# A change to a kernel

A Trainium2 kernel in raw Bass. Each change is traced through the code before it is run; then its result is given, and at the end why.

## The inputs

From the reference program:

~~~python
D_MODEL = 1024
BATCH = 1
SEQ = 512
DEPTH = 2
HEAD_DIM = 64
ROPE_THETA = 10000.0
NORM_EPS = 1e-6
BLOCK = 128
A_HEADS = 6
IDX_HEADS = 8
IDX_DIM = 64
TOPK_MAX = 256
B_GROUPS = ((128, 1), (512, 4), (2048, 16))
B_HEADS_PER_GROUP = 4
B_HEADS = B_HEADS_PER_GROUP * len(B_GROUPS)
C_HEADS = 8
C_KV_HEADS = 2
C_WINDOW = 128
N_BRANCHES = 3
D_FF = 4 * D_MODEL
IN_WIDTHS = (A_HEADS * HEAD_DIM, HEAD_DIM, HEAD_DIM,
             IDX_HEADS * IDX_DIM, IDX_DIM, IDX_HEADS,
             B_HEADS * HEAD_DIM, B_HEADS * HEAD_DIM, B_HEADS * HEAD_DIM,
             C_HEADS * HEAD_DIM, C_KV_HEADS * HEAD_DIM, C_KV_HEADS * HEAD_DIM,
             N_BRANCHES * D_MODEL)
IN_WIDTH = sum(IN_WIDTHS)
SB_HEADS = 4
MLA_HEADS = 4
RWKV_HEADS = 8
SB_WIDTH = SB_HEADS * HEAD_DIM
MLA_WIDTH = MLA_HEADS * HEAD_DIM
RWKV_WIDTH = RWKV_HEADS * HEAD_DIM
MIX_WIDTH = SB_WIDTH + MLA_WIDTH + RWKV_WIDTH
MLA_Q_LORA = 192
MLA_KV_LORA = 128
MLA_NOPE_DIM = 64
MLA_ROPE_DIM = 32
def setup_inputs(seed=0):
    out = dict(first_inputs(seed))
    for name, value in second_inputs(seed + 1).items():
        if name != "x":
            out[name + "_2"] = value
    return out
def setup_inputs(seed=0):
    import zlib
    import numpy as np
    out = dict(_drawn_inputs(seed))
    spreads = {}
    factors = {'idx_k_norm': 3.262,
     'sinks': 8.0,
     'mla_q_norm_2': 8.0,
     'mla_kv_norm_2': 8.0,
     'rwkv_w2_2': 3.809,
     'rwkv_a0_2': 6.695,
     'rwkv_gn_g_2': 8.0,
     'rwkv_gn_b_2': 8.0,
     'ffn_conv_b_2': 8.0}
    for name, (base, spread) in spreads.items():
        noise = np.random.default_rng([zlib.crc32(name.encode()), seed]).standard_normal(out[name].shape)
        drawn = base * np.exp(spread * noise) if base else spread * noise
        out[name] = __import__('jax').numpy.asarray(drawn.astype(out[name].dtype))
    for name, factor in factors.items():
        out[name] = (out[name] * factor).astype(out[name].dtype)
    return out
~~~

## The kernel

This version passes the check below. Parts that the changes do not touch are left out, as marked.

~~~python
from contextlib import ExitStack
import numpy as np
import concourse.bass as bass
from concourse import mybir
F32 = mybir.dt.float32
F32R = mybir.dt.float32r
I32 = mybir.dt.int32
ALU = mybir.AluOpType
ACT = mybir.ActivationFunctionType
AX_X = mybir.AxisListType.X
P = 128
L = 512
D = 1024
DC = D // P
TB = L // P
DEPTH = 2
HD = 64
A_HEADS, IDX_HEADS, B_GROUP_HEADS, C_HEADS = 6, 8, 4, 8
# ... lines 19 to 21 left out
NEG = -1.0e30
TAKEN = -3.0e38
ALPHA = float((2 * DEPTH) ** 0.25)
T_IK, T_AQ, T_AK, T_IQ, T_BQ, T_BK, T_CQ, T_CK = 0, 1, 4, 5, 9, 15, 21, 25
N_QK = 27
# ... lines 27 to 40 left out
P1_ATTN, P1_MLP, P1_IK, P1_SINK, P1_FINAL, P1_NSINK = 0, 8, 16, 17, 25, 40
N_P1 = 33
C1_INV, C1_SIGN, C1_ID, C1_ONE, C1_BLK, C1_CAUSAL, C1_WIN, C1_DIL = 0, 1, 2, 130, 258, 386, 514, 770
C1_DIL16 = C1_DIL + 4 * L
# ... lines 45 to 47 left out
QW = NOPE + RD
# ... lines 49 to 70 left out
    def up(self, instruction, by=1):
        instruction.then_inc(self.sem, by)
        self.n += by
        return self.sem, self.base + self.n
class Banks:
    def __init__(self, start=0, count=8):
        self.fills, self.at, self.next, self.count = [start] * 8, {}, 0, count
    def plan(self, name):
        b = self.next
        self.next = (b + 1) % self.count
        self.fills[b] += 1
        self.at[name] = (b, self.fills[b], 0)
    def plan_body(self, names, times):
        at = []
        before = list(self.fills)
# ... lines 86 to 94 left out
def build(nc, d, debug=False, stop=None):
    ctx = ExitStack()
    with ctx:
# ... lines 98 to 102 left out
        def sb(name, shape, dt=F32):
# ... lines 104 to 109 left out
        cst = place("cst", 4096, 4800)
        prm = place("prm", 8896, 200)
        small = place("small", 9096, 64)
        ctx.enter_context(nc.sbuf_tensor("fence", [P, ROOM], F32))
        ps = ctx.enter_context(nc.psum_tensor("ps", [P, 8, L], F32))
# ... lines 115 to 124 left out
        for turn, names in enumerate((SHARED + EVEN, SHARED + ODD)):
            sems = []
            own = [sem(f"{n}_{turn}") for n in ("act_own", "dve_own", "loaded")]
            sets.append((sems, [sem(f"bank{b}_full_{turn}") for b in range(8)], [sem(f"bank{b}_read_{turn}") for b in range(8)],
                         [sem(f"raw{i}_landed_{turn}") for i in range(4)], {n: sem(f"{n}_{turn}") for n in names}, *own))
        stored = sem("stored")
        sems, full, read, landed, S, act_own, dve_own, loaded = sets[0]
        def close_block():
# ... lines 133 to 135 left out
            sems, full, read, landed, S, act_own, dve_own, loaded = sets[1 if sems is sets[0][0] else 0]
# ... lines 137 to 140 left out
        causal = cst[:, C1_CAUSAL:C1_CAUSAL + P]
        u_hi, u_lo = place("u_hi", 9160, DC, L, dt=F32R), place("u_lo", 13256, DC, L, dt=F32R)
        qk = place("qk", 34488, N_QK, L)
# ... lines 144 to 151 left out
        pt = place("pt", 31176, 2, 1536)
        score = place("score", 7176, 3, L)
# ... lines 154 to 167 left out
        def banks_counted(sy):
            for b in range(8):
                sy.sem_inc(read[b], 1)
                sy.sem_inc(full[b], 1)
        def come_ahead(sy):
            for j in range(2):
                sy.sem_inc(landed[j], 16)
        def bank_to_fill(pe, jobs, name, it=None):
            b, n, per = jobs.at[name]
            if per:
                pe.wait_ge(read[b], it * per + (n - 1))
            elif n > 1:
                pe.wait_ge(read[b], n - 1)
            return b
        def bank_filled(eng, jobs, name, it=None):
            b, n, per = jobs.at[name]
            eng.wait_ge(full[b], it * per + n if per else n)
            return b
        def read_of(jobs, name, it=None):
            b, n, per = jobs.at[name]
            return read[b], (it * per + n if per else n)
# ... lines 189 to 219 left out
        def token_inverse(dve, jobs, name, own, roots=1, eps=1e-6):
            b = bank_filled(dve, jobs, name)
            nc.vector.tensor_scalar(token_cols, ps[:, b, 0:2 * TB:2], 1.0 / D, eps, ALU.mult, ALU.add).then_inc(read[b], 1)
            dve.wait_ge(S["root"], roots)
            dve.wait_ge(*own.up(nc.vector.reciprocal(token_cols, token_cols)))
            nc.vector.tensor_copy(flat[:, :, :], token_cols.unsqueeze(2).to_broadcast([P, TB, P])).then_inc(S["spread"], 1)
        def token_turn(pe, last_read=None):
# ... lines 227 to 231 left out
            m.then_inc(S["turned"], 1)
# ... lines 233 to 257 left out
        def norm_apply(dve, gain, r, x, dst=None, lo=False):
# ... lines 259 to 278 left out
        def split_w_hi(act, W, k, count, width=2048):
            raw, hi, lo = W
            nc.scalar.activation(hi[:, k % 2, 0:width], raw[:, k % raw.shape[1], 0:width], ACT.Copy).then_inc(S["w_hi"], 1)
# ... lines 282 to 299 left out
        def dense_tile(pe, jobs, name, W, k, half, first_wait=None, it=None, x=None, first=0):
# ... lines 301 to 304 left out
            for c in range(DC):
                if first_wait is not None:
# ... lines 307 to 317 left out
        def w1_pieces(layer, i):
# ... lines 319 to 321 left out
            if k >= S1_V:
                first = i if i % 2 else i - 1
                to = WA_raw[:, i % 4, :].rearrange("p (k c) -> p k c", c=512)
                rows = slice((i - first) * DC // 2, (i - first + 1) * DC // 2)
# ... lines 326 to 334 left out
        def fetch_next(sy, layer):
            sy.dma_start(prm[:, 0:N_P1], d["prm1"][layer:layer + 1].rearrange("a p c -> p (a c)")).then_inc(S["ahead"], 16)
# ... lines 337 to 351 left out
        def fetch_next2(sy, layer, room):
            sy.wait_ge(S["kept_prm"], 1)
            sy.dma_start(prm[:, 0:N_P2], d["prm2"][layer:layer + 1].rearrange("a p c -> p (a c)")).then_inc(S["ahead"], 16)
# ... lines 355 to 373 left out
        jobs = Banks()
        jobs.plan("sum")
        with nc.Block() as block:
            @block.sync
            def _(sy):
                sy.dma_start(swp[:, 0, :].bitcast(I32), d["pos"]).then_inc(landed[0], 16)
                sy.dma_start(cst[:, 0:C1_ID], d["cst1"][:, 0:C1_ID]).then_inc(landed[0], 16)
                for c in range(DC):
                    sy.dma_start(h[:, c, :], d["x"][c]).then_inc(loaded, 16)
                sy.dma_start(cst[:, C1_ID:C1_CAUSAL], d["cst1"][:, C1_ID:C1_CAUSAL]).then_inc(landed[1], 16)
                fetch_next(sy, 0)
                sy.dma_start(cst[:, C1_CAUSAL:N_C1], d["cst1"][:, C1_CAUSAL:N_C1]).then_inc(landed[2], 16)
# ... lines 386 to 396 left out
            def _(dve, jobs=jobs):
# ... lines 398 to 407 left out
                for dst, quarter in ((sin, 0.0), (cos, 0.25)):
# ... lines 409 to 423 left out
                    nc.vector.tensor_scalar(dst, dst, -3.1415925, None, ALU.max).then_inc(S["rope_arg"], 1)
# ... lines 425 to 428 left out
                nc.vector.tensor_scalar(sin, sin, cst[:, C1_SIGN:C1_SIGN + 1], None, ALU.mult).then_inc(dve_own, 1)
            @block.scalar
            def _(act, jobs=jobs):
                def wave(n, dst):
                    act.wait_ge(S["rope_arg"], n + 1)
                    nc.scalar.activation(dst, dst, ACT.Sin).then_inc(S["rope_sin"], 1)
# ... lines 435 to 443 left out
        for layer in range(DEPTH):
# ... lines 445 to 489 left out
            with nc.Block() as block:
# ... lines 491 to 500 left out
                def _(pe, jobs=jobs):
# ... lines 502 to 513 left out
                    def values(i, s):
                        for kh in range(2):
                            slab_ready(pe, i + kh)
                            w_hi, w_lo = (w.rearrange("p (k c) -> p k c", c=512)[:, :, 0:V_WIDTH[s]]
                                          for w in (WA_hi[:, (i + kh) % 3, :], WA_lo[:, (i + kh) % 4, :]))
                            for tb in range(TB):
                                b = bank_to_fill(pe, jobs, ("v", s, tb)) if kh == 0 else jobs.at["v", s, tb][0]
                                tok = slice(tb, L, TB) if s == 1 else slice(tb * P, (tb + 1) * P)
                                for k in range(DC // 2):
                                    c = kh * DC // 2 + k
                                    m = product3(ps[:, b, 0:V_WIDTH[s]], u_hi[:, c, tok], u_lo[:, c, tok], w_hi[:, k, :], w_lo[:, k, :],
                                                 c == 0, c == DC - 1)
                                if kh == 1:
                                    m.then_inc(full[b], 1)
                                elif (s, tb) == (0, TB - 1):
                                    m.then_inc(S["v_half"], 1)
                                if (s, kh, tb) == (0, 0, 0):
                                    b = bank_to_fill(pe, jobs, "ik_sum")
                                    pe.wait_ge(S["ik_squared"], 1)
                                    nc.tensor.matmul(ps[:, b, :], blk, iksq, start=True, stop=True).then_inc(full[b], 1)
                    def index(b, hp):
                        if b == 1:
                            pe.wait_ge(S["roped"], 1 + TILES.index(T_IQ + hp))
                        for e in range(2):
                            bank = bank_to_fill(pe, jobs, ("index", b, 2 * hp + e))
                            r = slice(HD * e, HD * e + HD)
                            nc.tensor.matmul(ps[:, bank, 0:(b + 1) * P], qk[r, T_IQ + hp, b * P:(b + 1) * P],
                                             qk[r, T_IK, 0:(b + 1) * P], start=True, stop=True).then_inc(full[bank], 1)
# ... lines 542 to 555 left out
                def _(act, jobs=jobs):
                    act.sem_inc(S["w_hi"], AHEAD)
# ... lines 558 to 567 left out
                    def index(b, hp):
                        for e in range(2):
# ... lines 570 to 573 left out
                            nc.scalar.activation(rel[:, e, 0:(b + 1) * P], ps[:, bank, 0:(b + 1) * P], ACT.Relu,
                                                 scale=HD ** -0.5).then_inc(read[bank], 1)
                    for i, k in enumerate(SLABS):
                        if i in VPAIR:
# ... lines 578 to 583 left out
                            for tb in range(TB):
# ... lines 585 to 587 left out
                                else:
# ... lines 589 to 592 left out
                                    nc.scalar.activation(iw[:, tb, :], ps[:, b, at + 3 * HD:at + 3 * HD + IDX_HEADS], ACT.Copy,
                                                         scale=IDX_HEADS ** -0.5).then_inc(read[b], 1)
# ... lines 595 to 617 left out
                def _(dve, jobs=jobs):
# ... lines 619 to 624 left out
                    def rope(i, t, src, done):
                        dve.wait_ge(S["swapped"], 4 * (i + 1))
                        nc.vector.tensor_tensor(qk[:, t, :], src, cos, ALU.mult).then_inc(*done[:2])
                        dve.wait_ge(*own.up(nc.vector.tensor_tensor(halves[:, i % 2, :], halves[:, i % 2, :], sin, ALU.mult)))
                        dve.wait_ge(done[0], done[2])
                        if t in SHARED_TILE:
                            lower, upper = slice(0, HD), slice(HD, P)
                            for to, row, frm in ((SHARED_TILE[t], upper, upper), (SHARED_TILE[t], lower, upper), (t, upper, lower)):
                                dve.wait_ge(*own.up(nc.vector.tensor_tensor(qk[row, to, :], qk[frm, t, :], halves[frm, i % 2, :],
# ... lines 634 to 642 left out
                    def index(b, hp):
                        w = (b + 1) * P
                        for e in range(2):
# ... lines 646 to 651 left out
                            if hd == 0:
                                nc.vector.tensor_scalar(score[:, b - 1, 0:w], rel[:, e, 0:w], iw[:, b, hd:hd + 1], None,
                                                        ALU.mult).then_inc(S["iscored"], 1)
                            else:
                                dve.wait_ge(S["iscored"], i)
                                nc.vector.scalar_tensor_tensor(score[:, b - 1, 0:w], rel[:, e, 0:w], iw[:, b, hd:hd + 1],
                                                               score[:, b - 1, 0:w], ALU.mult, ALU.add).then_inc(S["iscored"], 1)
                        if hp == IDX_HEADS // 2 - 1:
                            dve.wait_ge(S["iscored"], IDX_HEADS * b)
                            dve.wait_ge(*own.up(nc.vector.tensor_tensor(score[:, b - 1, b * P:w], score[:, b - 1, b * P:w],
                                                                        causal, ALU.add)))
                    def topk():
                        for b in range(1, TB):
                            row = score[:, b - 1, 0:(b + 1) * P]
                            for _ in range(TOPK // 8):
                                yield b
                                dve.wait_ge(*own.up(nc.vector.max(out=small[:, 32:40], in_=row)))
                                dve.wait_ge(*own.up(nc.vector.match_replace(out=row, in_to_replace=small[:, 32:40],
                                                                            in_values=row, imm_value=TAKEN)))
                            dve.wait_ge(*own.up(nc.vector.tensor_scalar(row, row, TAKEN / 2, NEG, ALU.is_gt, ALU.mult)))
# ... lines 672 to 675 left out
                    nc.vector.tensor_scalar(rstd, ps[:, b, :], 1.0 / HD, 1e-6, ALU.mult, ALU.add).then_inc(read[b], 1)
                    dve.wait_ge(S["root"], 1)
                    dve.wait_ge(*own.up(nc.vector.reciprocal(rstd, rstd)))
                    nc.vector.scalar_tensor_tensor(ikn[0:HD], ikn[0:HD], prm[0:HD, P1_IK:P1_IK + 1], rstd[0:HD], ALU.mult, ALU.mult)\
# ... lines 680 to 683 left out
                    for n, t in enumerate(TILES):
                        if n < 2:
                            continue
# ... lines 687 to 689 left out
                        for _ in range(2 + n % 2):
                            if row is not None and n - 1 >= INDEX_AT[row * IDX_HEADS // 2 - 1]:
                                row = next(picks, None)
                    while row is not None:
                        row = next(picks, None)
            close_block()
            b_units = [("B", j, r) for r in range(TB) for j in range(B_GROUP_HEADS // 2)]
            c_units = [("C", j, b) for b in range(TB) for j in range(C_HEADS // 2)]
            a_units = [("A", j, b) for b in range(TB) for j in range(A_HEADS // 2)]
            units = []
            for i, unit in enumerate(b_units):
                units += [unit, *c_units[2 * i:2 * i + 2], *a_units[3 * i // 2:3 * (i + 1) // 2]]
            def unit_width(unit):
                br, hd, b = unit
                return 6 * P if br == "B" else min(b + 1, 2) * P if br == "C" else (b + 1) * P
            def steps():
                for k in range(len(units) + 5):
                    yield [k - lag if 0 <= k - lag < len(units) else None for lag in (0, 1, 3, 4, 5)]
            FIRST = 1024
            BY_DVE = [k for k, unit in enumerate(units) if unit[0] == "B" or k >= len(units) - 2]
            SHARED = [k for k in BY_DVE if units[k][0] == "B"]
            def heads_of_dve(k):
                return 0 if k not in BY_DVE else 1 if k in SHARED else 2
            def heads_of_pool(k):
                return 2 - heads_of_dve(k)
            def turned(k):
# ... lines 716 to 731 stand in the diff
            def half(hd):
                return slice(HD * (hd % 2), HD * (hd % 2) + HD)
            def exps(k):
                return sc[k % 4], unit_width(units[k])
            def per_unit(at, k):
                return small[:, at + 2 * (k % 4):at + 2 * (k % 4) + 2]
            MIN_AT, DEN_AT, INV_AT, SINK_AT, PART_AT = 0, 8, 16, 24, 32
            def turn_done(eng, jobs, k):
                bank, n, _ = jobs.at["pt", k, len(turned(k)) - 1]
                eng.wait_ge(full[bank], n)
            with nc.Block() as block:
                @block.sync
                def _(sy, jobs=jobs):
                    last_b = max(k for k, unit in enumerate(units) if unit[0] == "B")
                    for e in range(2):
                        bank, n, _ = jobs.at["logits", last_b, 1, e]
                        sy.wait_ge(full[bank], n)
                    fetch_ahead(sy, WC[0], d["w1"], S1_MERGE, SLOT)
                @block.tensor
                def _(pe, jobs=jobs):
                    def logits(k):
# ... lines 753 to 758 stand in the diff
                                if br == "A":
                                    nc.tensor.matmul(ps[:, bank, 0:w], qk[r, T_AQ + j, b * P:(b + 1) * P],
                                                     qk[r, T_AK, 0:w], start=True, stop=True).then_inc(full[bank], 1)
                                elif br == "C":
# ... lines 763 to 778 stand in the diff
                        for part, cs in enumerate(turned(k)):
                            last, mine = cs[-1] // n, heads_of_dve(k)
                            if mine:
                                pe.wait_ge(S["scaled_dve"], sum(map(heads_of_dve, range(k))) + min(last + 1, mine))
                            if last >= mine:
                                pe.wait_ge(S["scaled"], sum(map(heads_of_pool, range(k))) + last + 1 - mine)
                            bank = bank_to_fill(pe, jobs, ("pt", k, part))
                            for c in cs:
                                out, src = ps[:, bank, (c % 4) * P:(c % 4 + 1) * P], x[:, c // n, c % n * P:(c % n + 1) * P]
                                m = nc.tensor.transpose(out, src, ident)
                            m.then_inc(full[bank], 1)
                    def values(k):
                        br, j, b = units[k]
                        n = unit_width(units[k]) // P
                        for part in range(len(turned(k))):
                            pe.wait_ge(*read_of(jobs, ("pt", k, part)))
                        bank = bank_to_fill(pe, jobs, ("o", k))
                        for c in range(n):
                            for e in range(2):
                                hd = 2 * j + e
                                if br == "A":
                                    v = av[:, c, :]
                                elif br == "C":
                                    v = cv[:, b + 1 - n + c, hd // 4 * HD:(hd // 4 + 1) * HD]
                                elif c < 4:
                                    v = bv[:, c, hd * HD:(hd + 1) * HD]
                                else:
                                    v = bv[:, b, (4 * (c - 3) + hd) * HD:(4 * (c - 3) + hd + 1) * HD]
# ... lines 807 to 819 stand in the diff
                        b, m, _ = jobs.at["o", k - 2]
                        eng.wait_ge(full[b], m)
                    cs = turned(k)[part]
                    return bank, pt[:, k % 2, cs[0] * P:(cs[-1] + 1) * P], ps[:, bank, 0:len(cs) * P]
                def pt_by_dve(k):
                    return units[k][0] == "B"
                @block.scalar
                def _(act, jobs=jobs):
                    for s0, s1, s2, s3, s4 in steps():
                        if s1 is not None:
                            k = s1
                            x, w = exps(k)
                            act.wait_ge(S["row_min"], k + 1)
                            if units[k][0] == "C":
                                nc.scalar.activation(per_unit(SINK_AT, k), per_unit(SINK_AT, k), ACT.Exp)
                            for e in range(2):
                                nc.scalar.activation(x[:, e, 0:w], x[:, e, 0:w], ACT.Exp, bias=per_unit(MIN_AT, k)[:, e:e + 1],
                                                     scale=-1.0, accum_out=per_unit(DEN_AT, k)[:, e:e + 1]).then_inc(S["exped"], 1)
                        if s4 is not None:
                            k = s4
                            bank = bank_filled(act, jobs, ("o", k))
                            tile, cols = o_place(units[k])
                            nc.scalar.activation(o_hi[:, tile, cols], ps[:, bank, 0:P], ACT.Copy).then_inc(S["o_kept"], 1)
                        if s2 == len(units) - 4:
                            act.wait_ge(S["ahead"], 32)
                            nc.scalar.activation(WC[1][:, 0, 0:FIRST], WC[0][:, 0, 0:FIRST], ACT.Copy).then_inc(S["first_hi"], 1)
                        if s2 is not None and not pt_by_dve(s2):
                            for part in range(len(turned(s2))):
                                bank, dst, src = pt_copy(act, jobs, s2, part)
                                nc.scalar.activation(dst, src, ACT.Copy).then_inc(read[bank], 1)
                @block.gpsimd
                def _(pool, jobs=jobs):
                    for k in range(len(units)):
                        x, w = exps(k)
                        if not heads_of_pool(k):
                            continue
                        pool.wait_ge(S["den_ready"], k + 1)
                        for e in range(heads_of_dve(k), 2):
                            nc.gpsimd.tensor_scalar(x[:, e, 0:w], x[:, e, 0:w], per_unit(INV_AT, k)[:, e:e + 1], None, ALU.mult)\
                              .then_inc(S["scaled"], 1)
                @block.vector
                def _(dve, jobs=jobs):
# ... lines 862 to 904 stand in the diff
                            tile, cols = o_place(units[k])
# ... lines 906 to 915 stand in the diff
                            dve.wait_ge(S["exped"], 2 * (k + 1))
                            if units[k][0] == "C":
                                dve.wait_ge(*own.up(nc.vector.tensor_tensor(den, den, per_unit(SINK_AT, k), ALU.add)))
                            nc.vector.reciprocal(per_unit(INV_AT, k), den).then_inc(S["den_ready"], 1)
                            if k in BY_DVE:
                                x, w = exps(k)
                                dve.wait_ge(S["den_ready"], k + 1)
                                for e in range(heads_of_dve(k)):
                                    nc.vector.tensor_scalar(x[:, e, 0:w], x[:, e, 0:w], per_unit(INV_AT, k)[:, e:e + 1], None, ALU.mult)\
                                      .then_inc(S["scaled_dve"], 1)
                            if k == len(units) - 1:
                                dve.wait_ge(S["first_hi"], 1)
                                nc.vector.tensor_tensor(WC[2][:, 0, 0:FIRST], WC[0][:, 0, 0:FIRST], WC[1][:, 0, 0:FIRST].bitcast(F32),
                                                        ALU.subtract)
            close_block()
            m_hi, m_lo = place("m_hi", 26568, DC, L, dt=F32R), place("m_lo", 30664, DC, L, dt=F32R)
            gate, gtmp = place("gate", 34760, 3, L), place("gtmp", 36296, 3, L)
            BR = {0: (0, 3), 1: (3, 2), 2: (5, 4)}
            jobs = Banks(start=1)
            jobs.plan_body([(w, q, j) for q in range(2) for w in ("gate", "branch") for j in range(3)], DC // 2)
            for n in range(DC):
                jobs.plan(("wo", n))
            jobs.plan("sum")
            N_C = N_MERGE + N_WO
# ... lines 940 to 942 left out
            with nc.Block() as block:
# ... lines 944 to 1032 left out
                def _(dve, jobs=jobs):
                    dve.sem_inc(S["gated"], 1)
                    dve.sem_inc(S["m_lo"], 1)
# ... lines 1036 to 1065 left out
                    for n in range(DC):
# ... lines 1067 to 1069 left out
                        dve.sem_inc(S["h_ready"], 1)
# ... lines 1071 to 1090 left out
            with nc.Block() as block:
                @block.sync
                def _(sy, jobs=jobs):
# ... lines 1094 to 1097 left out
                    sy.sem_inc(S["slab_used"], 1)
# ... lines 1099 to 1108 left out
                    else:
                        for c in (slice(0, C1_ID), slice(C2_CAUSAL, C2_SIN)):
                            sy.dma_start(cst[:, c], d["cst2"][:, c]).then_inc(loaded, 16)
                        for to, frm in ((slice(0, 96), slice(0, 96)), (slice(96, P), slice(64, 96))):
                            sy.dma_start(cst[to, C2_SIN:N_C2], d["cst2"][frm, C2_SIN:N_C2]).then_inc(loaded, 16)
# ... lines 1114 to 1126 left out
                            dense_tile(pe, jobs, ("up", t), WF, t // 2, t % 2, it=hf)
# ... lines 1128 to 1174 left out
                def _(act, jobs=jobs):
                    act.sem_inc(S["w_hi"], AHEAD)
# ... lines 1177 to 1204 left out
                def _(pool):
                    pool.sem_inc(S["w_lo"], AHEAD)
# ... lines 1207 to 1213 left out
                    if layer == DEPTH - 1:
# ... lines 1215 to 1220 left out
                        nc.gpsimd.tensor_copy(i4[HD:P, :, 0, :], i4[HD:P, :, 1, :]).then_inc(S["k_ready"], 1)
# ... lines 1222 to 1224 left out
                def _(dve, jobs=jobs):
                    dve.sem_inc(S["hid_sq"], 2)
# ... lines 1227 to 1232 left out
                    for hf in range(2):
                        for t in range(HF):
# ... lines 1235 to 1241 left out
                            dve.sem_inc(S["hid_sq"], 1)
# ... lines 1243 to 1245 left out
                        for n in range(DC):
                            b = bank_filled(dve, jobs, ("down", n), hf)
                            nc.vector.tensor_tensor(h[:, n, :], h[:, n, :], ps[:, b, :], ALU.add).then_inc(read[b], 1)
                            if hf == 1:
                                dve.wait_ge(*read_of(jobs, ("down", n), hf))
                                dve.sem_inc(S["h_ready"], 1)
# ... lines 1252 to 1274 left out
        before = place("before", 15304, PAIRS, L)[:, :, :]
# ... lines 1276 to 1286 left out
        for layer in range(DEPTH):
# ... lines 1288 to 1317 left out
            with nc.Block() as block:
# ... lines 1319 to 1394 left out
                def _(act, jobs=jobs):
# ... lines 1396 to 1402 left out
                    act.sem_inc(S["w_hi"], AHEAD)
                    for c in range(DC):
                        act.wait_ge(S["normed"], c + 1)
                        for dst, done in ((u_hi, "u_hi"), (h, "ln_out")):
                            nc.scalar.activation(dst[:, c, :], h[:, c, :], ACT.Identity,
                                                 bias=small[:, NORM_SHIFT + c:NORM_SHIFT + c + 1]).then_inc(S[done], 1)
                            act.wait_ge(S["u_hi"], c + 1)
                    act.wait_ge(S["prm_ready"], 1)
                    for n, t in enumerate(TILES):
                        b = bank_filled(act, jobs, ("t", t))
                        if t < T2_RW:
                            dst = [sbqk[:, 0, :], sbqk[:, 1, :], sbqk[:, 2, :], sbqk[:, 3, :], cq[:, 0, :], cq[:, 1, :],
                                   ckv][t]
                            nc.scalar.activation(dst, ps[:, b, :], ACT.Copy).then_inc(read[b], 1)
# ... lines 1417 to 1429 left out
                        for at, dst, src in ((T2_CQ, msq[:, 0, :], cq[:, 0, :]), (T2_CQ + 1, msq[0:64, 1, :], cq[0:64, 1, :]),
                                             (T2_CKV, msq[:, 2, :], ckv)):
                            if t == at:
                                act.wait_ge(*read_of(jobs, ("t", t)))
                                nc.scalar.activation(dst, src, ACT.Square).then_inc(S["mla_squared"], 1)
# ... lines 1435 to 1557 left out
            ROW_MIN, ROW_DEN, ROW_INV = 0, 8, 16
# ... lines 1559 to 1574 left out
            with nc.Block() as block:
                @block.tensor
                def _(pe, jobs=jobs):
                    for what, a in STEPS:
# ... lines 1579 to 1601 left out
                        if what == "O":
                            pe.wait_ge(S["sb_weight"], 2 * a + 2)
                            b = bank_to_fill(pe, jobs, ("O", a))
                            for c in range(TB):
                                for e in range(2):
                                    hd = 2 * a + e
                                    i = nc.tensor.matmul(ps[half(hd), b, c * P:L], sbv[:, c, hd * HD:(hd + 1) * HD],
                                                         zs[e][:, zcols(c)], start=(c == 0), stop=(c == TB - 1),
                                                         skip_group_check=True)
# ... lines 1611 to 1660 left out
                def _(act, jobs=jobs):
                    own = Signal(act_own)
                    for what, a in STEPS:
                        if what == "A":
# ... lines 1665 to 1670 left out
                            nc.scalar.activation(sp[a % 2], sp[a % 2], ACT.Exp, scale=-1.0).then_inc(S["sb_exp"], 1)
# ... lines 1672 to 1677 left out
                        if what == "Q":
                            t = QUARTER[a]
                            act.wait_ge(S["scanned"], PAIRS)
                            nc.scalar.activation(grow[a], since[:, :, t], ACT.Exp, scale=-DECAY).then_inc(S["first_exp"], 1)
                            nc.scalar.activation(before[:, :, t], before[:, :, t], ACT.Exp, scale=DECAY).then_inc(S["first_exp"], 1)
# ... lines 1683 to 1690 left out
                        if what == "K":
                            b = bank_filled(act, jobs, ("K", a))
                            nc.scalar.activation(mk[0:HD, 2 * a, :], ps[0:HD, b, :], ACT.Copy)
                            nc.scalar.activation(mk[0:HD, 2 * a + 1, :], ps[HD:P, b, :], ACT.Copy).then_inc(read[b], 1)
# ... lines 1695 to 1698 left out
                        if what == "E":
                            for e in range(2):
                                act.wait_ge(*read_of(jobs, ("G", a, e)))
                                nc.scalar.activation(logits_of(a, e), logits_of(a, e), ACT.Exp, bias=per_pair(ROW_MIN, a)[:, e:e + 1],
                                                     scale=-1.0, accum_out=per_pair(ROW_DEN, a)[:, e:e + 1]).then_inc(S["exped"], 1)
# ... lines 1704 to 1739 left out
                def _(dve, jobs=jobs):
# ... lines 1741 to 1743 left out
                    for what, a in STEPS:
                        if what == "Z":
# ... lines 1746 to 1748 left out
                            for e in range(2):
                                for g in ZGROUPS:
                                    b = bank_filled(dve, jobs, ("z", 2 * a + e, g))
                                    x = zs[e][:, zgroup(g)]
                                    nc.vector.tensor_scalar(x, ps[:, b, 0:x.shape[1]], HD ** -0.5, None, ALU.mult).then_inc(read[b], 1)
# ... lines 1754 to 1778 left out
                        if what == "G":
                            w = unit(a)[2]
                            for e in range(2):
# ... lines 1782 to 1785 left out
                                nc.vector.tensor_tensor_reduce(out=logits_of(a, e), in0=ps[:, b, 0:w],
                                                               in1=cst[:, C2_CAUSAL + L - w:C2_CAUSAL + L],
                                                               scale=-(QW ** -0.5), scalar=-NEG, op0=ALU.add, op1=ALU.min,
                                                               accum_out=per_pair(ROW_MIN, a)[:, e:e + 1]).then_inc(read[b], 1)
# ... lines 1790 to 1834 left out
            def mask(c):
# ... lines 1836 to 1849 left out
            AFTER = {"p2": ("ip2", ALU.add), "mt": ("q2", ALU.subtract), "m2": ("im2", ALU.add)}
# ... lines 1851 to 1931 left out
            def front_pe(pe, jobs, g, what):
                b = bank_to_fill(pe, jobs, (what, g))
                src = dict(a=alpha, b=beta, k=rk, r=rr, v=rv)
# ... lines 1935 to 1946 left out
            def front_dve(dve, jobs, g, what):
# ... lines 1948 to 1950 left out
                src = blocks(ps[:, b, :])
# ... lines 1952 to 2078 left out
            with nc.Block() as block:
# ... lines 2080 to 2085 left out
                def _(pe, jobs=jobs):
                    for what in FRONT:
                        front_pe(pe, jobs, 0, what)
                    for g in range(NR + 1):
                        for s in range(len(SOLVE)):
                            if g < NR:
                                for res, lhs, rhs, _ in SOLVE[s]:
# ... lines 2093 to 2095 left out
                                    for j in range(2 * PAIRS):
                                        at = slice(j * CH, (j + 1) * CH)
                                        for r in ROWS:
                                            m = nc.tensor.matmul(ps[r, b, at], T(lhs, g)[r, at], T(rhs, g)[r, at],
                                                                 start=(j == 0), stop=(j == 2 * PAIRS - 1),
                                                                 skip_group_check=True)
# ... lines 2102 to 2111 left out
                def _(act, jobs=jobs):
# ... lines 2113 to 2121 left out
                    for g in range(NR + 1):
                        for s in range(len(SOLVE)):
# ... lines 2124 to 2128 left out
                            if g > 0:
                                what, c = CHAIN[s], 2 * (g - 1) + s // 4
                                if what in "rx":
                                    b = bank_filled(act, jobs, (what, c))
                                    nc.scalar.activation(rbuf if what == "r" else xbuf, ps[:, b, 0:PAIRS * CH], ACT.Copy,
                                                         scale=-1.0 if what == "r" else 1.0).then_inc(read[b], 1)
# ... lines 2135 to 2160 left out
                def _(dve, jobs=jobs):
# ... lines 2162 to 2172 left out
                    for g in range(NR + 1):
                        for s in range(len(SOLVE)):
                            if g < NR:
                                for res, _, _, who in SOLVE[s]:
                                    if who != "act":
                                        b = bank_filled(dve, jobs, (res, g))
                                        dst = inv[g % 2] if res == "inv" else T(res, g)
# ... lines 2180 to 2184 left out
                                for res, *_ in SOLVE[s]:
                                    if res in AFTER:
                                        dst, op = AFTER[res]
# ... lines 2188 to 2322 left out
            with nc.Block() as block:
# ... lines 2324 to 2398 left out
                            dense_tile(pe, jobs, ("up", j), W2, j, 1, it=it)
# ... lines 2400 to 2403 left out
                        dense_tile(pe, jobs, ("up", f"t{j}"), W2, j, 1)
# ... lines 2405 to 2440 left out
                def _(act, jobs=jobs):
                    act.sem_inc(S["gelu"], 1)
                    for k in range(4):
                        act.wait_ge(landed[k], 16)
                        src = W2[0][:, k, :] if k < 2 else WO_raw[:, k, :]
# ... lines 2446 to 2456 left out
                    def pair(conv, up, k, it, j, landings, m=-1):
                        b = bank_filled(act, jobs, conv, it)
                        act.wait_ge(S["gelu"], k + 1)
                        nc.scalar.activation(cv2, ps[:, b, :], ACT.Identity, bias=col(P2_CB, k),
                                             scale=col(P2_CW + 2 * FF2, k)).then_inc(S["mixed"], 1)
# ... lines 2462 to 2525 left out
                def _(dve, jobs=jobs):
                    own = Signal(dve_own)
                    def wo_lo(k):
                        src = W2[0][:, k, :] if k < 2 else WO_raw[:, k, :]
# ... lines 2530 to 2637 left out
def _first_weights(w_in, w_a, w_b, w_c, w_o, w_up, w_down):
    o = W_OFF
    r = lambda name, n, at=0: list(range(o[name] + at, o[name] + at + n))
    qk = (r("ik", 64) * 2 + r("aq", 384) + r("ak", 64) * 2 + r("iq", 512) + r("bq", 768) + r("bk", 768) + r("cq", 512)
# ... lines 2642 to 2648 left out
        cut = lambda w, c0: w[:, c0 + n * P:c0 + (n + 1) * P].reshape(-1, P, P).transpose(1, 0, 2).reshape(P, -1)
# ... lines 2650 to 2653 left out
    for half in range(2):
# ... lines 2655 to 2660 left out
def _first_constants():
# ... lines 2662 to 2671 left out
    s2 = np.arange(2 * P)[None] - P
# ... lines 2673 to 2726 left out
def layout(x):
# ... lines 2728 to 2735 left out
    prm = np.zeros((DEPTH, P, N_P1), np.float32)
    for l in range(DEPTH):
        prm[l, :, P1_ATTN:P1_ATTN + 8] = _columns(f("attn_norm")[l])
        prm[l, :, P1_MLP:P1_MLP + 8] = _columns(f("mlp_norm")[l])
        prm[l, :, P1_IK] = np.tile(f("idx_k_norm")[l], 2)
# ... lines 2741 to 2747 left out
    prm = np.zeros((DEPTH, P, N_P2), np.float32)
# ... lines 2749 to 2772 left out
~~~

## The check

Each version is built for the chip and then run in the instruction-level simulator with its race detector on. The run must end, and the outputs must be finite and agree with the reference within bounds. A version can fail by a data race, a semaphore race, a deadlock, NaN or inf, wrong values, a read of memory that it has not written, or a refusal by the build. The simulator fills memory that was never written with NaN and refuses most reads of bytes that still belong to an earlier tile.

## Change 1, to the kernel above

~~~diff
--- before.py
+++ after.py
@@ -716,16 +716,20 @@
                 n = 2 * unit_width(units[k]) // P
                 return [range(at, min(at + 4, n)) for at in range(0, n, 4)]
             jobs = Banks()
-            for s0, s1, s2, s3, s4 in steps():
-                if s0 is not None:
-                    for part in range(2 if units[s0][0] == "B" else 1):
+            def products():
+                for n, (s0, s1, s2, s3, s4) in enumerate(steps()):
+                    kinds = (("logits", s0), ("turn", s2), ("values", s3))
+                    yield from (x for x in (kinds if n % 2 == 0 else kinds[::-1]) if x[1] is not None)
+            for what, k in products():
+                if what == "logits":
+                    for part in range(2 if units[k][0] == "B" else 1):
                         for e in range(2):
-                            jobs.plan(("logits", s0, part, e))
-                if s2 is not None:
-                    for part in range(len(turned(s2))):
-                        jobs.plan(("pt", s2, part))
-                if s3 is not None:
-                    jobs.plan(("o", s3))
+                            jobs.plan(("logits", k, part, e))
+                if what == "turn":
+                    for part in range(len(turned(k))):
+                        jobs.plan(("pt", k, part))
+                if what == "values":
+                    jobs.plan(("o", k))
             def o_place(unit):
                 br, j, b = unit
                 return {"A": 0, "B": 3, "C": 5}[br] + j, (slice(b, L, TB) if br == "B" else slice(b * P, (b + 1) * P))
@@ -753,6 +757,17 @@
                         br, j, b = units[k]
                         w = unit_width(units[k])
                         for part in range(2 if br == "B" else 1):
+                            if part == 1:
+                                banks = [bank_to_fill(pe, jobs, ("logits", k, part, e)) for e in range(2)]
+                                rows = slice(b, L, TB)
+                                for g in (1, 2):
+                                    for e, bank in enumerate(banks):
+                                        m = nc.tensor.matmul(ps[:, bank, (g - 1) * P:g * P], qk[half(e), T_BQ + 2 * g + j, rows],
+                                                             qk[half(e), T_BK + 2 * g + j, rows], start=(g == 1), stop=(g == 2),
+                                                             skip_group_check=True)
+                                        if g == 2:
+                                            m.then_inc(full[bank], 1)
+                                continue
                             for e in range(2):
                                 bank = bank_to_fill(pe, jobs, ("logits", k, part, e))
                                 r = half(e)
@@ -763,16 +778,9 @@
                                     nc.tensor.matmul(ps[:, bank, 0:w], qk[r, T_CQ + j, b * P:(b + 1) * P],
                                                      qk[r, T_CK + j // 2, (b + 1) * P - w:(b + 1) * P],
                                                      start=True, stop=True).then_inc(full[bank], 1)
-                                elif part == 0:
+                                else:
                                     nc.tensor.matmul(ps[:, bank, :], qk[r, T_BQ + j, b:L:TB], qk[r, T_BK + j, :],
                                                      start=True, stop=True).then_inc(full[bank], 1)
-                                else:
-                                    for g in (1, 2):
-                                        rows = slice(b, L, TB)
-                                        m = nc.tensor.matmul(ps[:, bank, (g - 1) * P:g * P], qk[r, T_BQ + 2 * g + j, rows],
-                                                             qk[r, T_BK + 2 * g + j, rows], start=(g == 1), stop=(g == 2),
-                                                             skip_group_check=True)
-                                    m.then_inc(full[bank], 1)
                     def turn(k):
                         x, w = exps(k)
                         n = w // P
@@ -807,13 +815,13 @@
                                 m = nc.tensor.matmul(ps[half(e), bank, 0:P], v, pt[:, k % 2, (e * n + c) * P:(e * n + c + 1) * P],
                                                      start=(c == 0), stop=(c == n - 1), skip_group_check=True)
                         m.then_inc(full[bank], 1)
-                    for s0, s1, s2, s3, s4 in steps():
-                        if s0 is not None:
-                            logits(s0)
-                        if s2 is not None:
-                            turn(s2)
-                        if s3 is not None:
-                            values(s3)
+                    for what, k in products():
+                        if what == "logits":
+                            logits(k)
+                        if what == "turn":
+                            turn(k)
+                        if what == "values":
+                            values(k)
                 def pt_copy(eng, jobs, k, part):
                     bank = bank_filled(eng, jobs, ("pt", k, part))
                     if k >= 2:
@@ -862,43 +870,47 @@
                     own = Signal(dve_own)
                     dve.wait_ge(*own.up(nc.vector.tensor_scalar(prm[:, P1_NSINK:P1_NSINK + C_HEADS],
                                                                 prm[:, P1_SINK:P1_SINK + C_HEADS], -1.0, None, ALU.mult)))
-                    for s0, s1, s2, s3, s4 in steps():
-                        if s0 is not None:
-                            k = s0
-                            br, j, b = units[k]
-                            x, w = exps(k)
-                            if k >= 4:
-                                turn_done(dve, jobs, k - 4)
-                            mn = per_unit(MIN_AT, k)
-                            part0, part1 = (small[:, PART_AT + 4 * (k % 2) + 2 * i:PART_AT + 4 * (k % 2) + 2 * i + 2] for i in range(2))
-                            if br == "B":
-                                mask = [cst[:, C1_DIL + b * L:C1_DIL + (b + 1) * L], cst[:, C1_DIL16:C1_DIL16 + 256]]
-                            elif br == "C":
-                                mask = [cst[:, C1_WIN + 256 - w:C1_WIN + 256]]
-                            else:
-                                mask = [causal if b == 0 else score[:, b - 1, 0:w]]
-                            for part, m in enumerate(mask):
-                                n = m.shape[1]
-                                for e in range(2):
-                                    bank = bank_filled(dve, jobs, ("logits", k, part, e))
-                                    out = (mn if br == "A" else part1 if part else part0)[:, e:e + 1]
-                                    i = nc.vector.tensor_tensor_reduce(out=x[:, e, part * L:part * L + n], in0=ps[:, bank, 0:n], in1=m,
-                                                                       scale=-(HD ** -0.5), scalar=-NEG, op0=ALU.add, op1=ALU.min,
-                                                                       accum_out=out)
-                                    i.then_inc(read[bank], 1)
-                            for part in range(len(mask)):
-                                for e in range(2):
-                                    dve.wait_ge(*read_of(jobs, ("logits", k, part, e)))
-                            if br == "B":
-                                nc.vector.tensor_tensor(mn, part0, part1, ALU.min).then_inc(S["row_min"], 1)
-                            elif br == "C":
-                                sink = slice(2 * j, 2 * j + 2)
-                                dve.wait_ge(*own.up(nc.vector.tensor_tensor(mn, part0, prm[:, P1_NSINK:P1_NSINK + C_HEADS][:, sink],
-                                                                            ALU.min)))
-                                nc.vector.tensor_tensor(per_unit(SINK_AT, k), mn, prm[:, P1_SINK:P1_SINK + C_HEADS][:, sink],
-                                                        ALU.add).then_inc(S["row_min"], 1)
-                            else:
-                                dve.sem_inc(S["row_min"], 1)
+                    def reduce(k):
+                        br, j, b = units[k]
+                        x, w = exps(k)
+                        if k >= 4:
+                            turn_done(dve, jobs, k - 4)
+                        mn = per_unit(MIN_AT, k)
+                        part0, part1 = (small[:, PART_AT + 4 * (k % 2) + 2 * i:PART_AT + 4 * (k % 2) + 2 * i + 2] for i in range(2))
+                        if br == "B":
+                            mask = [cst[:, C1_DIL + b * L:C1_DIL + (b + 1) * L], cst[:, C1_DIL16:C1_DIL16 + 256]]
+                        elif br == "C":
+                            mask = [cst[:, C1_WIN + 256 - w:C1_WIN + 256]]
+                        else:
+                            mask = [causal if b == 0 else score[:, b - 1, 0:w]]
+                        for part, m in enumerate(mask):
+                            n = m.shape[1]
+                            for e in range(2):
+                                bank = bank_filled(dve, jobs, ("logits", k, part, e))
+                                out = (mn if br == "A" else part1 if part else part0)[:, e:e + 1]
+                                i = nc.vector.tensor_tensor_reduce(out=x[:, e, part * L:part * L + n], in0=ps[:, bank, 0:n], in1=m,
+                                                                   scale=-(HD ** -0.5), scalar=-NEG, op0=ALU.add, op1=ALU.min,
+                                                                   accum_out=out)
+                                i.then_inc(read[bank], 1)
+                        for part in range(len(mask)):
+                            for e in range(2):
+                                dve.wait_ge(*read_of(jobs, ("logits", k, part, e)))
+                        if br == "B":
+                            nc.vector.tensor_tensor(mn, part0, part1, ALU.min).then_inc(S["row_min"], 1)
+                        elif br == "C":
+                            sink = slice(2 * j, 2 * j + 2)
+                            dve.wait_ge(*own.up(nc.vector.tensor_tensor(mn, part0, prm[:, P1_NSINK:P1_NSINK + C_HEADS][:, sink],
+                                                                        ALU.min)))
+                            nc.vector.tensor_tensor(per_unit(SINK_AT, k), mn, prm[:, P1_SINK:P1_SINK + C_HEADS][:, sink],
+                                                    ALU.add).then_inc(S["row_min"], 1)
+                        else:
+                            dve.sem_inc(S["row_min"], 1)
+                    def turned_out(s2):
+                        if s2 is not None and pt_by_dve(s2):
+                            for part in range(len(turned(s2))):
+                                bank, dst, src = pt_copy(dve, jobs, s2, part)
+                                nc.vector.tensor_copy(dst, src).then_inc(read[bank], 1)
+                    for n, (s0, s1, s2, s3, s4) in enumerate(steps()):
                         if s4 is not None:
                             k = s4
                             bank = bank_filled(dve, jobs, ("o", k))
@@ -906,10 +918,12 @@
                             dve.wait_ge(S["o_kept"], k + 1)
                             nc.vector.tensor_tensor(o_lo[:, tile, cols], ps[:, bank, 0:P], o_hi[:, tile, cols].bitcast(F32),
                                                     ALU.subtract).then_inc(read[bank], 1)
-                        if s2 is not None and pt_by_dve(s2):
-                            for part in range(len(turned(s2))):
-                                bank, dst, src = pt_copy(dve, jobs, s2, part)
-                                nc.vector.tensor_copy(dst, src).then_inc(read[bank], 1)
+                        if n % 2 == 1:
+                            turned_out(s2)
+                        if s0 is not None:
+                            reduce(s0)
+                        if n % 2 == 0:
+                            turned_out(s2)
                         if s1 is not None:
                             k = s1
                             den = per_unit(DEN_AT, k)
~~~

### Trace

1. Hunks in order.
 - Plan: `products()` yields logits, turn, values on even steps and values, turn, logits on odd ones. `jobs.plan` follows that order over the 8 banks.
 - PE `logits`, part 1: both banks are taken first, then the order is g1/e0, g1/e1, g2/e0, g2/e1, with `full[bank]` raised at g == 2.
 - PE `logits`, else branch: only part 0 of B remains.
 - PE main loop: driven by `products()`.
 - DVE: `reduce(k)` and `turned_out(s2)` become functions. The step order is now s4, then (odd) `turned_out`, `reduce` or (even) `reduce`, `turned_out`, then s1. Before it was s0, s4, s2, s1.
 - Buffers touched: `sc`, `small`, `pt`, `o_lo`. Semaphores: `full`, `read`, `row_min`, `o_kept`.

2. Plan against issue. Step n carries s0=n, s1=n-1, s2=n-3, s3=n-4, s4=n-5. Planner and PE both iterate `products()`, so fill numbers in `jobs.at` match issue order. Step 0: logits(0), 4 banks 0-3. Step 1: logits(1), unit C, banks 4-5. Step 3 (odd): turn(0), then logits(3). Step 4 (even): logits(4), turn(1), values(0). The DVE parity comes from `enumerate(steps())`, the same counter.

3. Names. `n` inside `reduce` is local, so `n % 2` in the loop keeps the step number. s4 and s1 each set their own `k`, and no later use of `br`, `j`, `b` from the old s0 block is printed in either. `own` is assigned before `reduce` is called. `half`, `jobs` and `bank_to_fill` exist where part 1 uses them. `turned_out(None)` is guarded.

4. Part 1 arithmetic. For each e the bank receives g=1 in columns 0:128 with `start=True`, then g=2 in columns 128:256 with `start=False`. Does e1's start clear e0's bits between the two? The clear covers one bank, as the Trainium skill's PSUM page gives it, and the two banks are consecutive modulo 8, so distinct. Columns 128:256 have clear bits at g=2 and are overwritten. Within one unit's part 1, row tiles 0:64 and 64:128 never write one bank. `full` for e0 rises on its own last matmul. Values equal the old ones.

5. Units. There are 36: B at 0, 4, 9, 13, 18, 22, 27, 31. Jobs in a step: at most 4 logits + 3 turn parts + 1 value = 8, so a job and the one 8 before it are never in the same step.

6. Can PE wait for ever on a bank? Job J needs the read of J-8, in an earlier step.
 - Logits of step m: read by `reduce(m)` in DVE step m. Even: DVE does s4 first, needing values(m-5) from PE step m-1, then reduces; PE issues logits first. Odd: DVE copies turn(m-3), which PE issued before logits(m).
 - Turn parts of step m: read in DVE or ACT step m. Even: DVE needs logits(m) first, as PE issued. `pt_copy` also needs the value job two units back, in PE step m-1.
 - Value of step m: read by DVE s4 at the start of step m+1, needing only DVE step m and ACT's `o_kept`.
 Every read of a job of PE step m thus needs nothing from PE step m+1.

7. The new pre-wait: e0's matmul now waits for e1's bank too. Could e1's J-8 need e0's result? J-8 lies in the previous step or earlier and by step 6 needs nothing of this step. For last B, k=31 (odd): step 31 is o27, pt28, four logits; step 30 ends pt27 (three), o26. J-8 is pt27 part 1, copied in DVE step 30. No cycle.

8. Is s4 before the reduce safe for ACT? DVE s4 of step n waits `o_kept` >= n-4. ACT issues that copy after exp(n-1), which waits `row_min` >= n, raised by `reduce(n-1)` in DVE step n-1. Closed. s1 then waits `exped` >= 2n from the same ACT exp.

9. Values twice running: even step n ends with values(n-4), odd n+1 begins with values(n-3). The latter waits on the reads of pt(n-3), copied in DVE or ACT step n; PE has issued logits(n) and turn(n-3). With n=12: values(8), then values(9); unit 9 is B and DVE copies it after `reduce(12)`. PE issued logits(12) first. The copy needs `full` of o(7), from step 11. Runs.

10. `pt` slot k%2: the copy of unit k waits `full` of ("o", k-2), so values(k-2) has finished reading. values(k) waits `read_of` every part. Neither line depends on the order of turn and values inside a step.

11. `sc[k%4]`: `reduce(k)` keeps `turn_done(k-4)`, whose turn is in PE step k-1. It waits for the last part. The TensorE page says MATMULs complete in program order, so earlier parts are done also. That turn waited for both scalings, so the exp and pool accesses of unit k-4 are over. The same chain covers the MIN, DEN, INV and SINK columns, reused every fourth unit.

12. `small[PART_AT]` alternates by k%2. `reduce(k)` still waits its own reads before the min, and the C branch still waits before reading `mn`. The A branch's `sem_inc` on `row_min` still follows the `read_of` waits. No wait was dropped in the move.

13. Semaphore counts: a bank's fill f waits `read` >= f-1, so its increments from ACT and DVE stay in fill order. A later wait for f can only find f or more, all after fill f was read.

14. Last steps. Sync waits both part-1 banks of unit 31, then loads WC[0]. On odd step 31 logits now come last, so values(27) and turn(28) are done too, and DVE has passed `reduce(30)`, because values(27) waits pt27. Previously J-8 was logits(30). The guarantee is no weaker. ACT's WC[1] copy is in step 35, after exp(34), hence after logits(34), as before. DVE's WC[2] write is in step 36: `reduce(35)` waited logits(35), after turn(32) and values(31) in PE order, so the same PE work precedes it. The placement of WC is left out, but no ordering was lost.

15. PSUM conflicts: each reader waits `full`, each refill waits `read`; ACT and DVE on an o bank are separated by `o_kept`.

16. Weighing: no fault found. The riskiest new access is part 1's paired bank acquisition combined with the late release of value banks. It closes because DVE s4 now stands before `reduce(s0)` and no step holds over 8 jobs. The forecast is that the version passes.

Verdict before the run: it passes the check (chance of passing: 94 in 100).

### Result

The version passed the check.

## Why change 1 passed

A near version deadlocked:

~~~text
DeadlockException: Deadlock detected!
simulate(): machine quiescent with 21 timeline(s) still parked — deadlock:
  core 0 I-2056: parked on SemWait { wait: SyncWait { sync_type: semaphore, id: 103, ant_name: Some("bank0_full_0"), wait_mode: sem_ge_imm, wait_value: Some(20), wait_reg: None }, receive_overhead_ns: 0 }
  core 0 I-2481: parked on SemWait { wait: SyncWait { sync_type: semaphore, id: 118, ant_name: Some("bank7_read_0"), wait_mode: sem_ge_imm, wait_value: Some(12), wait_reg: None }, receive_overhead_ns: 12 }
[cut]
~~~

From that version to this one:

~~~diff
--- before.py
+++ after.py
@@ -906,5 +906,10 @@
                         else:
                             dve.sem_inc(S["row_min"], 1)
-                    def take(s2, s4):
+                    def turned_out(s2):
+                        if s2 is not None and pt_by_dve(s2):
+                            for part in range(len(turned(s2))):
+                                bank, dst, src = pt_copy(dve, jobs, s2, part)
+                                nc.vector.tensor_copy(dst, src).then_inc(read[bank], 1)
+                    for n, (s0, s1, s2, s3, s4) in enumerate(steps()):
                         if s4 is not None:
                             k = s4
@@ -914,15 +919,10 @@
                             nc.vector.tensor_tensor(o_lo[:, tile, cols], ps[:, bank, 0:P], o_hi[:, tile, cols].bitcast(F32),
                                                     ALU.subtract).then_inc(read[bank], 1)
-                        if s2 is not None and pt_by_dve(s2):
-                            for part in range(len(turned(s2))):
-                                bank, dst, src = pt_copy(dve, jobs, s2, part)
-                                nc.vector.tensor_copy(dst, src).then_inc(read[bank], 1)
-                    for n, (s0, s1, s2, s3, s4) in enumerate(steps()):
                         if n % 2 == 1:
-                            take(s2, s4)
+                            turned_out(s2)
                         if s0 is not None:
                             reduce(s0)
                         if n % 2 == 0:
-                            take(s2, s4)
+                            turned_out(s2)
                         if s1 is not None:
                             k = s1
~~~

The weak place is even step 22. `products()` makes job 95 `("o", 17)` (odd step 21 starts with values), jobs 96-98 turn(18), 99-100 logits(21), and 101-104 logits(22). Job 103, `("logits", 22, 1, 0)`, reuses the bank of job 95. That bank is released by the DVE subtraction for s4 = 17, in DVE step 22. The version puts `if s4 is not None:` before `reduce(s0)`, so the release needs nothing from logits(22).

The near version ran `take(s2, s4)` after `reduce(s0)` on even steps. `reduce(22)` waits for job 103, PE waits for job 95's read, and that read stands behind `reduce(22)`. The message fits: job 103 is bank 7, fill 13, so its `bank_to_fill` waits `bank7_read_0` >= 12. The `bank0_full_0` >= 20 wait matches job 152, `("logits", 31, 1, 0)`, which sync awaits: a downstream victim. The rule comes from the code: an engine must not wait for a fill before issuing the read that frees its bank.

The older kernel also had s0 before s4, but values ended every PE step there, so a value eight jobs back was never the one read in that same DVE step after the reduce.

The trace in hindsight. The forecast was right. Step 6 decided it: "DVE does s4 first, needing values(m-5) from PE step m-1", with value banks read at the start of the next DVE step. Step 16 named the same placement as what closes the risk. Recounted: step 7's pt27 part 1 is job 145, eight before job 153 (e1), and e0's is part 0, job 144; step 5's bound of 8 is safe, since the fullest step has 6 jobs. The trace never located step 22, the one place where the order matters most sharply. Step 14 rests partly on the left-out placement of WC. The simulator pass settles the doubt about waits closing a cycle in this build; a chip run was not run.

To carry over. When a change reorders how PSUM banks are filled in a ring of eight, number the jobs and, for each fill, check that the read freeing the job eight earlier is issued before its reading engine waits for the new fill.
